# Gate/up FFN weight split: the low half of one chunk per strip formed by ScalarE negation and an accumulating GpSimd DMA

A Trainium2 kernel in raw Bass, reviewed for correctness before it was run.

## The reference

~~~python
import jax, jax.numpy as jnp
from jax import lax
import numpy as np
D_MODEL = 2048
BATCH = 1
SEQ = 256
DEPTH = 1
HEAD_DIM = 128
D_MIX = D_MODEL
N_MIX_HEADS = D_MIX // HEAD_DIM
N_GMLP_GROUPS = N_MIX_HEADS // 4
N_RET_HEADS = (N_MIX_HEADS - N_GMLP_GROUPS) // 2
N_MLA_HEADS = N_MIX_HEADS - N_GMLP_GROUPS - N_RET_HEADS
RET_WIDTH = N_RET_HEADS * HEAD_DIM
MLA_WIDTH = N_MLA_HEADS * HEAD_DIM
GMLP_WIDTH = N_GMLP_GROUPS * HEAD_DIM
Q_LORA_RANK = D_MODEL // 4
KV_LORA_RANK = 512
QK_NOPE_DIM = 128
QK_ROPE_DIM = 64
V_HEAD_DIM = HEAD_DIM
QK_HEAD_DIM = QK_NOPE_DIM + QK_ROPE_DIM
CHUNK = 128
BLOCK_Q = 128
D_FF = ((8 * D_MODEL // 3 + 255) // 256) * 256
ROPE_BASE = 10000.0
EPS = 1e-6
IN_SIZES = [RET_WIDTH, RET_WIDTH, RET_WIDTH, RET_WIDTH,
            Q_LORA_RANK, KV_LORA_RANK, QK_ROPE_DIM,
            GMLP_WIDTH, GMLP_WIDTH]
IN_SPLITS = [int(s) for s in np.cumsum(IN_SIZES)[:-1]]
D_IN = int(sum(IN_SIZES))
kernel_name = "hybrid_retention_mla_gmlp_swiglu"
def rms_norm(x, gain):
    xf = x.astype(jnp.float32)
    y = xf * lax.rsqrt(jnp.mean(xf * xf, axis=-1, keepdims=True) + EPS)
    return (y * gain.astype(jnp.float32)).astype(x.dtype)
def rope_tables(positions, dim):
    inv = 1.0 / (ROPE_BASE ** (jnp.arange(0, dim, 2, dtype=jnp.float32) / dim))
    ang = positions.astype(jnp.float32)[..., None] * inv
    return jnp.cos(ang)[:, :, None, :], jnp.sin(ang)[:, :, None, :]
def apply_rope(x, cos, sin):
    x1, x2 = jnp.split(x.astype(jnp.float32), 2, axis=-1)
    return jnp.concatenate([x1 * cos - x2 * sin, x2 * cos + x1 * sin], axis=-1).astype(x.dtype)
def retention(q, k, v):
    B, S, H, Dh = q.shape
    n = S // CHUNK
    log_gamma = jnp.log1p(-jnp.exp2(-5.0 - jnp.arange(H, dtype=jnp.float32)))
    idx = jnp.arange(CHUNK, dtype=jnp.float32)
    rel = idx[:, None] - idx[None, :]
    inner_decay = jnp.where(rel >= 0, jnp.exp(log_gamma[:, None, None] * jnp.maximum(rel, 0.0)), 0.0)
    q_decay = jnp.exp(log_gamma[None, :] * (idx[:, None] + 1.0))
    k_decay = jnp.exp(log_gamma[None, :] * (CHUNK - 1.0 - idx[:, None]))
    chunk_decay = jnp.exp(log_gamma * CHUNK)
    qc = q.reshape(B, n, CHUNK, H, Dh)
    kc = k.reshape(B, n, CHUNK, H, Dh) * (Dh ** -0.5)
    vc = v.reshape(B, n, CHUNK, H, Dh)
    scores = jnp.einsum('bnihd,bnjhd->bnhij', qc, kc) * inner_decay.astype(q.dtype)
    inner = jnp.einsum('bnhij,bnjhd->bnihd', scores, vc)
    kv = jnp.einsum('bnjhd,bnjhe->bnhde', kc * k_decay[:, :, None].astype(k.dtype), vc).astype(jnp.float32)
    def step(state, kv_n):
        return chunk_decay[None, :, None, None] * state + kv_n, state
    _, prev = lax.scan(step, jnp.zeros((B, H, Dh, Dh), jnp.float32), jnp.moveaxis(kv, 1, 0))
    prev = jnp.moveaxis(prev, 0, 1).astype(q.dtype)
    cross = jnp.einsum('bnihd,bnhde->bnihe', qc * q_decay[:, :, None].astype(q.dtype), prev)
    return (inner + cross).reshape(B, S, H, Dh)
def causal_block_attention(q, k, v):
    B, S, H, Dqk = q.shape
    Dv = v.shape[-1]
    nb = S // BLOCK_Q
    scale = Dqk ** -0.5
    qb = jnp.moveaxis(q.reshape(B, nb, BLOCK_Q, H, Dqk), 1, 0)
    k_pos = jnp.arange(S)
    def one_block(args):
        i, q_blk = args
        s = jnp.einsum('bqhd,bkhd->bhqk', q_blk, k).astype(jnp.float32) * scale
        q_pos = i * BLOCK_Q + jnp.arange(BLOCK_Q)
        s = jnp.where(k_pos[None, :] <= q_pos[:, None], s, -jnp.inf)
        p = jax.nn.softmax(s, axis=-1).astype(v.dtype)
        return jnp.einsum('bhqk,bkhd->bqhd', p, v)
    out = lax.map(one_block, (jnp.arange(nb), qb))
    return jnp.moveaxis(out, 0, 1).reshape(B, S, H, Dv)
def chunked_spatial_gating(u, v, v_gain, w_s, b_s):
    B, S, G, Dg = v.shape
    n = S // CHUNK
    v = rms_norm(v, v_gain.reshape(G, Dg))
    mask = jnp.tril(jnp.ones((CHUNK, CHUNK), dtype=bool))
    w = jnp.where(mask[None], w_s, 0.0).astype(v.dtype)
    vc = v.reshape(B, n, CHUNK, G, Dg)
    s = jnp.einsum('gts,bnsgc->bntgc', w, vc) + b_s.T[None, None, :, :, None].astype(v.dtype)
    return u * s.reshape(B, S, G, Dg)
def hybrid_layer(x, rope_ret, rope_mla, attn_norm, w_in, mla_q_norm, w_uq, mla_kv_norm, w_ukv,
                 gmlp_v_norm, gmlp_w_s, gmlp_b_s, mix_norm, w_out, ffn_norm, w_gate, w_up, w_down):
    B, S, _ = x.shape
    h = rms_norm(x, attn_norm)
    z = h @ w_in
    r_q, r_k, r_v, r_g, c_q, c_kv, k_pe, g_u, g_v = jnp.split(z, IN_SPLITS, axis=-1)
    cos_r, sin_r = rope_ret
    rq = apply_rope(r_q.reshape(B, S, N_RET_HEADS, HEAD_DIM), cos_r, sin_r)
    rk = apply_rope(r_k.reshape(B, S, N_RET_HEADS, HEAD_DIM), cos_r, sin_r)
    y_ret = retention(rq, rk, r_v.reshape(B, S, N_RET_HEADS, HEAD_DIM))
    cos_m, sin_m = rope_mla
    mq = (rms_norm(c_q, mla_q_norm) @ w_uq).reshape(B, S, N_MLA_HEADS, QK_HEAD_DIM)
    q_nope, q_pe = jnp.split(mq, [QK_NOPE_DIM], axis=-1)
    mq = jnp.concatenate([q_nope, apply_rope(q_pe, cos_m, sin_m)], axis=-1)
    mkv = (rms_norm(c_kv, mla_kv_norm) @ w_ukv).reshape(B, S, N_MLA_HEADS, QK_NOPE_DIM + V_HEAD_DIM)
    k_nope, mv = jnp.split(mkv, [QK_NOPE_DIM], axis=-1)
    k_pe = apply_rope(k_pe.reshape(B, S, 1, QK_ROPE_DIM), cos_m, sin_m)
    mk = jnp.concatenate([k_nope, jnp.broadcast_to(k_pe, (B, S, N_MLA_HEADS, QK_ROPE_DIM))], axis=-1)
    y_mla = causal_block_attention(mq, mk, mv)
    gu = jax.nn.gelu(g_u).reshape(B, S, N_GMLP_GROUPS, HEAD_DIM)
    gv = jax.nn.gelu(g_v).reshape(B, S, N_GMLP_GROUPS, HEAD_DIM)
    y_gm = chunked_spatial_gating(gu, gv, gmlp_v_norm, gmlp_w_s, gmlp_b_s)
    y = jnp.concatenate([y_ret, y_mla, y_gm], axis=2)
    y = rms_norm(y, mix_norm.reshape(N_MIX_HEADS, HEAD_DIM)).reshape(B, S, D_MIX)
    y = jnp.concatenate([y[..., :RET_WIDTH] * jax.nn.silu(r_g), y[..., RET_WIDTH:]], axis=-1)
    x = x + y @ w_out
    h = rms_norm(x, ffn_norm)
    return x + (jax.nn.silu(h @ w_gate) * (h @ w_up)) @ w_down
def setup_inputs(seed: int = 0) -> dict:
    key = jax.random.key(seed)
    ks = jax.random.split(key, 20)
    f32 = jnp.float32
    def w(k, shape, fan_in):
        return jax.random.normal(k, shape, f32) * (fan_in ** -0.5)
    def gain(k, shape):
        return 1.0 + 0.02 * jax.random.normal(k, shape, f32)
    L = DEPTH
    tri = jnp.tril(jnp.ones((CHUNK, CHUNK), f32))
    w_s = jax.random.normal(ks[10], (L, N_GMLP_GROUPS, CHUNK, CHUNK), f32) * (CHUNK ** -0.5) * tri
    return {
        "x": jax.random.normal(ks[0], (BATCH, SEQ, D_MODEL), f32),
        "positions": jnp.broadcast_to(jnp.arange(SEQ, dtype=jnp.int32), (BATCH, SEQ)),
        "attn_norm": gain(ks[1], (L, D_MODEL)),
        "w_in": w(ks[2], (L, D_MODEL, D_IN), D_MODEL),
        "mla_q_norm": gain(ks[3], (L, Q_LORA_RANK)),
        "w_uq": w(ks[4], (L, Q_LORA_RANK, N_MLA_HEADS * QK_HEAD_DIM), Q_LORA_RANK),
        "mla_kv_norm": gain(ks[5], (L, KV_LORA_RANK)),
        "w_ukv": w(ks[6], (L, KV_LORA_RANK, N_MLA_HEADS * (QK_NOPE_DIM + V_HEAD_DIM)), KV_LORA_RANK),
        "gmlp_v_norm": gain(ks[7], (L, GMLP_WIDTH)),
        "gmlp_w_s": w_s,
        "gmlp_b_s": 1.0 + 0.02 * jax.random.normal(ks[11], (L, N_GMLP_GROUPS, CHUNK), f32),
        "mix_norm": gain(ks[12], (L, D_MIX)),
        "w_out": w(ks[13], (L, D_MIX, D_MODEL), D_MIX),
        "ffn_norm": gain(ks[14], (L, D_MODEL)),
        "w_gate": w(ks[15], (L, D_MODEL, D_FF), D_MODEL),
        "w_up": w(ks[16], (L, D_MODEL, D_FF), D_MODEL),
        "w_down": w(ks[17], (L, D_FF, D_MODEL), D_FF),
        "final_norm": gain(ks[18], (D_MODEL,)),
    }
def reference(x, positions, attn_norm, w_in, mla_q_norm, w_uq, mla_kv_norm, w_ukv, gmlp_v_norm,
              gmlp_w_s, gmlp_b_s, mix_norm, w_out, ffn_norm, w_gate, w_up, w_down, final_norm):
    rope_ret = rope_tables(positions, HEAD_DIM)
    rope_mla = rope_tables(positions, QK_ROPE_DIM)
    for l in range(DEPTH):
        x = hybrid_layer(x, rope_ret, rope_mla, attn_norm[l], w_in[l], mla_q_norm[l], w_uq[l],
                         mla_kv_norm[l], w_ukv[l], gmlp_v_norm[l], gmlp_w_s[l], gmlp_b_s[l],
                         mix_norm[l], w_out[l], ffn_norm[l], w_gate[l], w_up[l], w_down[l])
    return rms_norm(x, final_norm)
_drawn_inputs = setup_inputs
def setup_inputs(seed=0):
    import zlib
    import numpy as np
    out = dict(_drawn_inputs(seed))
    spreads = {}
    factors = {'mla_q_norm': 6.444,
     'mla_kv_norm': 4.258,
     'gmlp_v_norm': 8.0,
     'gmlp_b_s': 8.0,
     'mix_norm': 4.099,
     'ffn_norm': 4.75,
     'final_norm': 2.828}
    for name, (base, spread) in spreads.items():
        noise = np.random.default_rng([zlib.crc32(name.encode()), seed]).standard_normal(out[name].shape)
        drawn = base * np.exp(spread * noise) if base else spread * noise
        out[name] = __import__('jax').numpy.asarray(drawn.astype(out[name].dtype))
    for name, factor in factors.items():
        out[name] = (out[name] * factor).astype(out[name].dtype)
    return out
~~~

## The kernel before

This version passed the check below.

Parts that the change does not touch are left out, as marked.

~~~python
from contextlib import ExitStack
import numpy as np
import concourse.bass as bass
from concourse import mybir
F32 = mybir.dt.float32
F32R = mybir.dt.float32r
I32 = mybir.dt.int32
ACT = mybir.ActivationFunctionType
ALU = mybir.AluOpType
AX = mybir.AxisListType
P = 128
TOK = 2
D = 2048
KT = D // P
COLS = 512
KC = 4
RING = 4
AHEAD = 3
RH, MH, GH = 6, 6, 4
QK = 192
PE_W = 64
D_FF = 5632
FS = D_FF // COLS
HKT = D_FF // P
EPS = 1e-6
G_ATTN, G_Q, G_KV, G_MIX, G_FFN, G_BS, G_ROWS = 0, 16, 20, 24, 40, 56, 60
C0 = 24
UQ0 = 36
UKV0 = 39
G0 = 42
O0 = 50
FF0 = 66
FB = KT // 2
DN0 = FF0 + FS * FB
N_CHUNKS = DN0 + HKT
SUMS = (0, 2, 4)
NS = len(SUMS)
ACT_OUT = 768
C_BASE, GU_BASE, GV_BASE = 3072, 4160, 4672
C_W = [512, 288, 288]
OUT_ORDER = [(0, 0), (1, 0), (0, 1), (1, 1), (0, 2), (1, 2), (0, 3), (1, 3)] + [
    (s, g) for s in (2, 3) for g in range(4)]
READERS = {"rt": "a", "rs": "v", "ro": "a", "cq": "av", "ck": "av", "pt": "a",
           "ms": "v", "ptr": "a", "mo": "a", "gs": "v", "yt": "av", "xt2": "av", "xs2": "a"}
UNITS = {}
X_PIECES = [(0, 2), (2, 4), (4, 8), (8, 12), (12, 16)]
def put(step, *units):
    UNITS.setdefault(step, []).extend(units)
RT0 = 26
for _s in range(RT0, RT0 + RH + 2):
    for _kind, _lag in (("ro", 2), ("rs", 1), ("rt", 0)):
        if 0 <= _s - RT0 - _lag < RH:
            put(_s, (_kind, _s - RT0 - _lag))
put(32, ("cq", 0), ("cq", 1))
put(37, ("ck", 0), ("ck", 1))
put(38, ("yt", 0))
put(39, ("yt", 1), ("yt", 2))
put(40, ("pt", 0), ("pt", 1))
MS0 = 42
# ... lines 60 to 69 left out
XS_SPLIT = {59: 0, 60: 1, 63: 2}
MID = 51
ORDER = [u for s in sorted(UNITS) for u in UNITS[s]]
INDEX = {u: n for n, u in enumerate(ORDER)}
def read_by(engine, n):
    return sum(engine in READERS[u[0]] for u in ORDER[:n + 1])
def build(nc, t):
    with ExitStack() as ctx:
# ... lines 78 to 80 left out
        def sem(name):
            return ctx.enter_context(nc.semaphore(name))
        K = 1024
# ... lines 84 to 145 left out
        SG = Z4 + 9 * K + 512
# ... lines 147 to 155 left out
        SM = H0 + 64 * K
# ... lines 157 to 160 left out
        S = at("stats", SM + 1664, [192])
# ... lines 162 to 183 left out
        ps = ctx.enter_context(nc.psum_tensor("ps", [P, 8, 512], F32))
        bank = [ps[:, i, :] for i in range(8)]
        def unit_bank(u):
            return bank[4 + INDEX[u] % 4]
        raw_in = [sem(f"raw_in{i}") for i in range(4)]
        half_in = [sem("half_in0"), sem("half_in1")]
        half_hi, half_lo, warm_set = sem("half_hi"), sem("half_lo"), sem("warm_set")
        hi_ready, lo_ready = sem("hi_ready"), sem("lo_ready")
        chunk_used = sem("chunk_used")
        xT_in = [sem(f"xT_in{i}") for i in range(4)]
        x_in = [sem("x_in0"), sem("x_in1")]
        xT_hi_made, xT_made = sem("xT_hi_made"), sem("xT_made")
        gains_in, ident_in, consts_in, causal_in, pos_in = (
            sem(n) for n in ("gains_in", "ident_in", "consts_in", "causal_in", "pos_in"))
        ws_in, vgain_in, fnorm_in = sem("ws_in"), sem("vgain_in"), sem("fnorm_in")
        eps_set = sem("eps_set")
        unit_filled = sem("unit_filled")
        unit_act, unit_dve = sem("unit_act"), sem("unit_dve")
        acc_done, acc_free = sem("acc_done"), sem("acc_free")
        first_free = sem("first_free")
        xs_filled, xs_sum, xs_hi, xs_made = sem("xs_filled"), sem("xs_sum"), sem("xs_hi"), sem("xs_made")
        sum_step, tops_hi = sem("sum_step"), sem("tops_hi")
        mix_done, mix_first, mix_step = sem("mix_done"), sem("mix_first"), sem("mix_step")
        part_done, mixed = sem("part_done"), sem("mixed")
        ffn_done, gate_set, hid_made = sem("ffn_done"), sem("gate_set"), sem("hid_made")
        turned, hid_kept = sem("turned"), sem("hid_kept")
        dx_split, dx_made = sem("dx_split"), sem("dx_made")
        res_done, res_added = sem("res_done"), sem("res_added")
        down_done = sem("down_done")
        proj_done, proj_free = sem("proj_done"), sem("proj_free")
        angles, sines, trig = sem("angles"), sem("sines"), sem("trig")
        pool_step, dve_step = sem("pool_step"), sem("dve_step")
        rotated, silu_g, ret_ready = sem("rotated"), sem("silu_g"), sem("ret_ready")
        cq_scaled, ck_scaled = sem("cq_scaled"), sem("ck_scaled")
        kpe_put, pe_rotated = sem("kpe_put"), sem("pe_rotated")
        masked, exped, inverted = sem("masked"), sem("exped"), sem("inverted")
        ws_masked, gv_ready, gm_sum = sem("ws_masked"), sem("gv_ready"), sem("gm_sum")
        mla_ready, gm_ready = sem("mla_ready"), sem("gm_ready")
        gained, scaled_act, scaled_dve = sem("gained"), sem("scaled_act"), sem("scaled_dve")
        table_set, out_done = sem("table_set"), sem("out_done")
        ACC_C, ACC_G, ACC_O = 10, 16, 20
        DONE_C, DONE_G, DONE_O = 6, 9, 11
        x_v = t["x"].rearrange("b (t p) c -> p (b t) c", p=P)
        xT_v = t["xT"].rearrange("(k p) n -> p k n", p=P)
# ... lines 228 to 237 left out
        def _(sp):
            def load(n, slot, src):
                sp.wait_ge(chunk_used, n - (RING - 1))
                k, c = src.shape[1], src.shape[2]
                sp.dma_start(raw[slot][:, 0:k, 0:c], src).then_inc(raw_in[slot], 16)
            for n in range(4):
                sp.dma_start(xT_raw[:, 4 * n:4 * n + 4, :], xT_v[:, 4 * n:4 * n + 4, :]).then_inc(xT_in[n], 16)
# ... lines 245 to 265 left out
            for n in range(O0, FF0):
                s, g = OUT_ORDER[n - O0]
                load(n, n % 4, w["w_out"][:, 4 * g:4 * g + 4, s * COLS:(s + 1) * COLS])
            def load_rows(n, slot, src):
                sp.wait_ge(chunk_used, n - (RING - 1))
                sp.dma_start(raw[slot][:].rearrange("p a b -> p (a b)").unsqueeze(1), src).then_inc(raw_in[slot], 16)
            with sp.Fori(0, FS) as i:
                for p in range(FB):
# ... lines 274 to 281 left out
        @block.gpsimd
        def _(pool):
            step = 0
            def then(ins):
                nonlocal step
                step += 1
                ins.then_inc(pool_step, 1)
                pool.wait_ge(pool_step, step)
            pool.wait_ge(consts_in, 32)
            pool.wait_ge(pos_in, 16)
            then(nc.gpsimd.tensor_copy(pos_f, pos_i[:]))
            for b in range(TOK):
# ... lines 294 to 298 left out
                rest -= c
            parts.append(float(np.float32(rest)))
            for unit in (2.0 ** 20, 2.0 ** 10, 1.0):
                magic = 1.5 * 2.0 ** 23 * unit
                then(nc.gpsimd.tensor_scalar(turns[:], ang[:], 1.0 / (2.0 * np.pi), magic, ALU.mult, ALU.add))
                then(nc.gpsimd.tensor_scalar(turns[:], turns[:], -magic, None, ALU.add))
                for c in parts:
                    then(nc.gpsimd.tensor_scalar(ang_t[:], turns[:], c, None, ALU.mult))
                    then(nc.gpsimd.tensor_tensor(ang[:], ang[:], ang_t[:], ALU.subtract))
            lim = float(np.nextafter(np.float32(np.pi), np.float32(0)))
            then(nc.gpsimd.tensor_scalar(ang[:], ang[:], lim, -lim, ALU.min, ALU.max))
            pool.sem_inc(angles, 1)
            pool.wait_ge(sines, 5)
            then(nc.gpsimd.tensor_tensor(turns[:], ang_t[:], ang_t[:], ALU.mult))
            for dst, src in ((cos_r[:, :, 0:64], turns[:, :, 0:64]), (cos_r[:, :, 64:128], turns[:, :, 0:64]),
                             (cos_m[:, :, 0:32], turns[:, :, 64:96]), (cos_m[:, :, 32:64], turns[:, :, 64:96])):
                then(nc.gpsimd.tensor_scalar(dst, src, -2.0, 1.0, ALU.mult, ALU.add))
            pool.sem_inc(trig, 1)
            pool.wait_ge(ws_in, 16)
            nc.gpsimd.affine_select(out=wsT, in_=wsT, compare_op=ALU.is_ge, fill=0.0, base=0,
                                    pattern=[[0, GH], [1, P]], channel_multiplier=-1).then_inc(ws_masked, 1)
        @block.scalar
        def _(act):
            def high(n, k=KC, c=COLS):
                act.wait_ge(raw_in[n % 4], 16 * (n // 4 + 1))
                nc.scalar.activation(w_hi[n % 4][:, 0:k, 0:c], raw[n % 4][:, 0:k, 0:c], ACT.Copy).then_inc(hi_ready, 1)
            def high_at(i, body, n, k=KC):
                act.wait_ge(raw_in[n % 4], i * (4 * body) + 16 * (n // 4 + 1))
                nc.scalar.activation(w_hi[n % 4][:, 0:k, :], raw[n % 4][:, 0:k, :], ACT.Copy).then_inc(hi_ready, 1)
            def unit(u):
                act.wait_ge(unit_filled, INDEX[u] + 1)
                return unit_bank(u)
            def split_hi(u, dst, gain):
                b, kt = unit(u), 2 * u[1]
                for k in (kt, kt + 1):
                    ins = nc.scalar.activation(dst[:, k, :], b[:, (k - kt) * 256:(k - kt + 1) * 256], ACT.Copy,
                                               scale=gcols[:, gain + k:gain + k + 1])
                ins.then_inc(unit_act, 1)
            def root(norm, n, width):
                act.wait_ge(norm.summed, n)
                nc.scalar.activation(norm.rms, norm.ss, ACT.Sqrt, bias=eps, scale=1.0 / width).then_inc(norm.rooted, 1)
            def sum_squares(norm, n, out, in_, accum):
                if n:
# ... lines 342 to 344 left out
            act.wait_ge(eps_set, 1)
            nc.scalar.activation(nx.rms[:, 0:1], eps, ACT.Copy).then_inc(table_set, 1)
            def split_x_hi(piece):
                k0, k1 = X_PIECES[piece]
# ... lines 349 to 352 left out
                ins.then_inc(xT_hi_made, 1)
            def high_half(n, half, landed, made):
                act.wait_ge(landed, 16)
                nc.scalar.activation(w_hi[n][:, half:half + 2, :], raw[n][:, half:half + 2, :], ACT.Copy).then_inc(made, 1)
            act.wait_ge(gains_in, 16)
            split_x_hi(0)
# ... lines 359 to 363 left out
            high_half(1, 2, raw_in[1], hi_ready)
            def evacuate(n, count, dsts, func=ACT.Copy, scale=None, banks=0, out=acc_free):
                act.wait_ge(acc_done, count + 1)
                for b, dst in enumerate(dsts):
                    if b:
                        act.wait_ge(chunk_used, n + 1)
                    nc.scalar.activation(dst, bank[banks + b][:, 0:dst.shape[-1]], func, scale=scale[:, b:b + 1]).then_inc(out, 1)
            split_x_hi(3)
            high(2)
# ... lines 373 to 391 left out
            with act.Fori(1, 6) as i:
# ... lines 393 to 395 left out
                nc.scalar.activation(z_ret[:, 0, bass.ds(i * COLS, COLS)], bank[0][:], ACT.Copy,
                                     scale=nx.r[:, 0:1]).then_inc(acc_free, 1)
                act.wait_ge(chunk_used, i * 4 + 4)
                nc.scalar.activation(z_ret[:, 1, bass.ds(i * COLS, COLS)], bank[1][:], ACT.Copy,
                                     scale=nx.r[:, 1:2]).then_inc(acc_free, 1)
                high_at(i, 4, 3 + AHEAD)
            for n in range(C0, UQ0):
# ... lines 403 to 407 left out
                if n == C0:
                    act.wait_ge(angles, 1)
                    for dst, src, scale in ((sin_r[:, :, 64:128], ang[:, :, 0:64], 1.0),
# ... lines 411 to 413 left out
                                            (ang_t[:], ang[:], 0.5)):
                        nc.scalar.activation(dst, src, ACT.Sin, scale=scale).then_inc(sines, 1)
                for u in UNITS.get(n, []):
                    kind, h = u
                    if kind == "rt":
                        nc.scalar.activation(qkT[:].rearrange("p a b -> p (a b)"), unit(u)[:], ACT.Copy).then_inc(unit_act, 1)
                    elif kind == "ro":
                        nc.scalar.activation(y_ret[:, :, h * P:(h + 1) * P],
                                             unit(u)[:, 0:256].rearrange("p (t d) -> p t d", t=TOK),
                                             ACT.Copy).then_inc(unit_act, 1)
                    elif kind == "cq":
                        split_hi(u, cqT_hi, G_Q)
# ... lines 426 to 442 left out
            for n in range(UQ0, G0):
                j, h = n - UQ0, 2 * ((n - UQ0) % 3)
                b0 = 2 * (n % 2)
                if n == UQ0:
                    for b in range(2):
                        nc.scalar.activation(pe[:, :, 6 + b, :], z_c[:, :, 2 * COLS:2 * COLS + PE_W], ACT.Copy).then_inc(kpe_put, 1)
                if n == UKV0:
                    act.wait_ge(kpe_put, 2)
# ... lines 451 to 456 left out
                if n < UKV0:
                    nc.scalar.activation(pe[:, :, h:h + 2, :],
                                         bank[b0 + 1][:, 0:256].rearrange("p (t a b) -> p t a b", t=TOK, a=2),
                                         ACT.Copy).then_inc(proj_free, 1)
                else:
                    nc.scalar.activation(v_mla[:, :, h * P:(h + 2) * P],
                                         bank[b0 + 1][:].rearrange("p (t d) -> p t d", t=TOK),
                                         ACT.Copy).then_inc(proj_free, 1)
                high(n + AHEAD, c=width(n + AHEAD))
                if n == 37:
# ... lines 467 to 469 left out
                for u in UNITS.get(n, []):
# ... lines 471 to 475 left out
                    elif kind == "pt":
                        nc.scalar.activation(peT[:, 2 * j:2 * j + 2, :].rearrange("p a b -> p (a b)"), unit(u)[:],
                                             ACT.Copy).then_inc(unit_act, 1)
            def split_pair_hi(u, b):
                pair = u[1]
                for j in range(2):
                    k = 2 * pair + j
                    ins = nc.scalar.activation(xp_hi[pair][:, j, :], b[:, j * 256:(j + 1) * 256], ACT.Copy,
                                               scale=gcols[:, G_FFN + k:G_FFN + k + 1])
                ins.then_inc(unit_act, 1)
            def fill_sums(u, b):
                pair, s = u[1], SUMS.index(u[1])
                if s:
                    act.wait_ge(xs_made, s)
                for j, blocks in ((0, xf[:, 0:2, :]), (1, xf[:, 2:4, :])):
                    k = 2 * pair + j
                    ins = nc.scalar.activation(blocks, b[:, j * 256:(j + 1) * 256].rearrange("p (t c) -> p t c", t=2),
                                               ACT.Copy, scale=gcols[:, G_FFN + k:G_FFN + k + 1])
                    if j == 0:
                        ins.then_inc(xs_filled, 1)
                ins.then_inc(unit_act, 1)
            def prep_hi(i, q):
                slot, p = (FF0 + q) % 4, q % FB
                act.wait_ge(raw_in[slot], i * (4 * FB) + 16 * ((FF0 + q) // 4 + 1))
                if p not in SUMS:
                    nc.scalar.activation(w_hi[slot][:], raw[slot][:], ACT.Copy).then_inc(hi_ready, 1)
                    return
                s, done = SUMS.index(p), SUMS.index(p) + NS * (q // FB)
                nc.scalar.activation(w_hi[slot][:, 1:4, :], raw[slot][:, 1:4, :], ACT.Copy).then_inc(hi_ready, 1)
                act.wait_ge(sum_step, i * (3 * NS) + 3 * (done + 1))
                nc.scalar.activation(t_hi[s % 2][:], t_sum[s % 2][:], ACT.Copy).then_inc(tops_hi, 1)
            x2_step = {55 + 1: 0, 57: 1, 61: 2, 65: 3}
            for n in range(G0, FF0):
                if n == G0 + 3:
                    act.wait_ge(pe_rotated, 1)
                    evacuate(n, DONE_G, [z_gv[:, b, :] for b in range(TOK)], ACT.Gelu_apprx_tanh, nx.r)
                if n == G0 + 7:
                    evacuate(n, DONE_G + 1, [z_gu[:, b, :] for b in range(TOK)], ACT.Gelu_apprx_tanh, nx.r)
                if n == O0:
                    root(nmla, 1, P)
                if n + AHEAD >= FF0:
                    prep_hi(0, n + AHEAD - FF0)
                elif n != MID:
                    high(n + AHEAD)
                if n in XS_SPLIT:
                    s = XS_SPLIT[n]
                    act.wait_ge(xs_sum, 3 * s + 3)
                    nc.scalar.activation(xp_hi[SUMS[s]][:], xf[:, 1:8, :], ACT.Copy).then_inc(xs_hi, 1)
                for u in UNITS.get(n, []):
                    kind, h = u
                    if kind == "ms":
                        act.wait_ge(masked, h + 1)
                        for b, cols in ((1, slice(0, 256)), (0, slice(256, 384))):
                            nc.scalar.activation(probs[:, cols], probs[:, cols], ACT.Exp, bias=nmax[:, b:b + 1],
                                                 scale=QK ** -0.5, accum_out=psums[:, b:b + 1]).then_inc(exped, 1)
                    elif kind == "ptr":
                        nc.scalar.activation(pT[:], unit(u)[:, 0:384], ACT.Copy).then_inc(unit_act, 1)
                    elif kind == "mo":
                        o = unit(u)
# ... lines 535 to 566 left out
            def keep_hidden(i, k):
                for u in range(2):
                    act.wait_ge(turned, i * 2 + (u - 1))
                    nc.scalar.activation(hid[:, bass.ds(i * 4 + (2 * u - 4), 2), :].rearrange("p a b -> p (a b)"),
                                         bank[3], ACT.Copy).then_inc(hid_kept, 1)
            def down_hi(i, k):
                n = DN0 + k
                act.wait_ge(raw_in[n % 4], i * 16 + 16 * (n // 4 + 1))
                nc.scalar.activation(w_hi[n % 4][:], raw[n % 4][:], ACT.Copy).then_inc(hi_ready, 1)
                act.wait_ge(hid_kept, 2 * FS if k >= HKT - 4 else 2 * FS - 2)
                nc.scalar.activation(dx_hi[k % 4][:], hid[:, bass.ds(i * 4 + k, 1), :].rearrange("p a b -> p (a b)"),
                                     ACT.Copy).then_inc(dx_split, 1)
            def ffn(i, first=False, last=False):
                for p in range(FB):
# ... lines 581 to 586 left out
                    if p == 4:
                        act.wait_ge(mix_done, i * 2 + 1)
                        if not first:
                            act.wait_ge(mixed, i * 2)
                        nc.scalar.activation(mix[:, 0, :], bank[4], ACT.Copy).then_inc(mix_first, 1)
                    if p == FB - 1:
                        if first:
                            act.wait_ge(nx2.ready, 1)
                        for b in range(TOK):
                            act.wait_ge(ffn_done, i * 3 + (2 * b + 1))
                            nc.scalar.activation(gate[:, b, :], bank[b], ACT.Silu,
                                                 scale=nx2.r[:, b:b + 1]).then_inc(gate_set, 1)
                    if last and p + AHEAD >= FB:
                        down_hi(0, p + AHEAD - FB)
# ... lines 601 to 608 left out
            for k in range(4):
                if k == 0:
                    keep_hidden(FS, k)
                    act.wait_ge(chunk_used, DN0)
                    act.dma_start(fnorm[:], t["final_norm"].partition_broadcast(P)).then_inc(fnorm_in, 16)
                down_hi(0, k + AHEAD)
# ... lines 615 to 619 left out
            for b in range(TOK):
# ... lines 621 to 627 left out
                nc.scalar.activation(nx3.rms[:, b:b + 1], nx3.ss[:, b:b + 1], ACT.Sqrt, bias=eps,
                                     scale=1.0 / D).then_inc(nx3.rooted, 1)
                act.wait_ge(nx3.ready, b + 1)
                act.wait_ge(gained, 4 * b + 4)
                cols = xin[:, b, 0:ACT_OUT]
                nc.scalar.activation(cols, cols, ACT.Copy, scale=nx3.r[:, b:b + 1]).then_inc(scaled_act, 1)
                act.wait_ge(scaled_act, b + 1)
                act.dma_start(out_v[:, b, 0:ACT_OUT], cols).then_inc(out_done, 16)
        @block.vector
        def _(dve):
# ... lines 638 to 663 left out
            def sum_heads(norm, squares_of, heads):
                dve.wait_ge(norm.squared, 1)
                nc.vector.tensor_reduce(norm.ss.rearrange("p (t h) -> p t h", t=TOK),
                                        squares_of.rearrange("p t (h d) -> p t h d", h=heads),
                                        AX.X, ALU.add).then_inc(norm.summed, 1)
            def invert(norm):
                dve.wait_ge(norm.rooted, 1)
# ... lines 671 to 678 left out
            def split_x_lo(piece):
# ... lines 680 to 685 left out
                ins.then_inc(xT_made, 1)
            def low_half(n, half, hi, made):
                dve.wait_ge(hi, n + 1)
                nc.vector.tensor_tensor(w_lo[n][:, half:half + 2, :], raw[n][:, half:half + 2, :],
                                        w_hi[n][:, half:half + 2, :].bitcast(F32), ALU.subtract).then_inc(made, 1)
            split_x_lo(0)
            low_half(0, 0, half_hi, half_lo)
# ... lines 693 to 709 left out
            for n in range(C0, UQ0):
# ... lines 711 to 720 left out
                if 0 <= h < RH:
# ... lines 722 to 734 left out
                    then(ins)
                    nc.vector.tensor_tensor(rot[:], rot[:], rot_t[:], ALU.add).then_inc(rotated, 1)
                if n == 30:
                    invert(ncq)
# ... lines 739 to 746 left out
            for n in range(UQ0, G0):
# ... lines 748 to 756 left out
                else:
                    dve.wait_ge(proj_free, 6)
                    dve.wait_ge(kpe_put, 2)
                    for b in range(TOK):
                        for half, other in ((0, 32), (32, 0)):
                            nc.vector.tensor_tensor(pe_t[:, b, :, half:half + 32], pe[:, b, :, other:other + 32],
                                                    sin_m[:, b, half:half + 32].unsqueeze(1).to_broadcast([P, 8, 32]), ALU.mult).then_inc(dve_step, 1)
                            step += 1
                    dve.wait_ge(dve_step, step)
                    for b in range(TOK):
                        ins = nc.vector.tensor_tensor(pe[:, b], pe[:, b], cos_m[:, b, :].unsqueeze(1).to_broadcast([P, 8, PE_W]), ALU.mult)
                    then(ins)
                    nc.vector.tensor_tensor(pe[:], pe[:], pe_t[:], ALU.add).then_inc(pe_rotated, 1)
                    low(n + AHEAD, c=width(n + AHEAD))
                for u in UNITS.get(n, []):
# ... lines 772 to 781 left out
                        out=xp_lo[pair][:, j, :], in0=b[:, j * 256:(j + 1) * 256],
                        scalar=gcols[:, G_FFN + k:G_FFN + k + 1], in1=xp_hi[pair][:, j, :].bitcast(F32),
                        op0=ALU.mult, op1=ALU.subtract)
                ins.then_inc(unit_dve, 1)
            def add_sums(u):
                s = SUMS.index(u[1])
                dve.wait_ge(unit_act, read_by("a", INDEX[u]))
                a21, a11, a12, a22 = (xf[:, j, :] for j in range(4))
                s1, n2, s3, s4 = (xf[:, j, :] for j in range(4, 8))
                nc.vector.tensor_tensor(s1, a22, a21, ALU.subtract).then_inc(xs_sum, 1)
                nc.vector.tensor_tensor(s3, a11, a21, ALU.subtract)
                dve.wait_ge(xs_sum, 3 * s + 1)
                nc.vector.tensor_tensor(n2, s1, a11, ALU.add).then_inc(xs_sum, 1)
                dve.wait_ge(xs_sum, 3 * s + 2)
                nc.vector.tensor_tensor(s4, a12, n2, ALU.subtract).then_inc(xs_sum, 1)
            def split_sums(s):
                dve.wait_ge(xs_hi, s + 1)
                nc.vector.tensor_tensor(xp_lo[SUMS[s]][:], xf[:, 1:8, :], xp_hi[SUMS[s]][:].bitcast(F32),
                                        ALU.subtract).then_inc(xs_made, 1)
            def prep_lo(i, q):
                n, slot, p = FF0 + q, (FF0 + q) % 4, q % FB
                if p not in SUMS:
                    dve.wait_ge(hi_ready, i * FB + (n + 1))
                    nc.vector.tensor_tensor(w_lo[slot][:], raw[slot][:], w_hi[slot][:].bitcast(F32),
                                            ALU.subtract).then_inc(lo_ready, 1)
                    return
                s, done = SUMS.index(p) % 2, SUMS.index(p) + NS * (q // FB)
                t1, t3, t2, t4 = (t_sum[s][:, j, :] for j in range(4))
                b12, b22, b21 = raw[slot][:, 0, :], raw[slot][:, 2, :], raw[slot][:, 3, :]
                dve.wait_ge(raw_in[slot], i * (4 * FB) + 16 * (n // 4 + 1))
                nc.vector.tensor_tensor(t_sum[s][:, 0:2, :], raw[slot][:, 1:3, :],
                                        b12.unsqueeze(1).to_broadcast([P, 2, COLS]), ALU.add).then_inc(sum_step, 1)
                dve.wait_ge(sum_step, i * (3 * NS) + (3 * done + 1))
                nc.vector.tensor_tensor(t2, t1, b22, ALU.add).then_inc(sum_step, 1)
                dve.wait_ge(sum_step, i * (3 * NS) + (3 * done + 2))
                nc.vector.tensor_tensor(t4, t2, b21, ALU.add).then_inc(sum_step, 1)
                dve.wait_ge(sum_step, i * (3 * NS) + (3 * done + 3))
                dve.wait_ge(hi_ready, i * FB + (n + 1))
                nc.vector.tensor_tensor(w_lo[slot][:, 1:4, :], raw[slot][:, 1:4, :], w_hi[slot][:, 1:4, :].bitcast(F32),
                                        ALU.subtract)
                dve.wait_ge(tops_hi, i * NS + (done + 1))
                nc.vector.tensor_tensor(t_lo[s][:], t_sum[s][:], t_hi[s][:].bitcast(F32),
                                        ALU.subtract).then_inc(lo_ready, 1)
            out_step = {56: 0, 57: 1, 61: 2, 65: 3}
            for n in range(G0, FF0):
                if n in out_step:
                    s = out_step[n]
                    dve.wait_ge(acc_done, DONE_O + s + 1)
                    for b in range(TOK):
                        if b:
                            dve.wait_ge(chunk_used, n + 1)
                        cols = xin[:, b, s * COLS:(s + 1) * COLS]
                        nc.vector.tensor_tensor(cols, bank[2 * (s % 2) + b][:], cols, ALU.add).then_inc(acc_free, 1)
                if n == O0:
                    invert(nmla)
# ... lines 837 to 847 left out
                for u in UNITS.get(n, []):
# ... lines 849 to 862 left out
                    elif kind == "gs":
# ... lines 864 to 866 left out
                        for j in range(2):
                            g = 2 * h + j
                            cols = z_gu[:, :, g * P:(g + 1) * P]
                            nc.vector.scalar_tensor_tensor(
                                out=cols, in0=b[:, j * 256:(j + 1) * 256].rearrange("p (t c) -> p t c", t=TOK),
                                scalar=gcols[:, G_BS + g:G_BS + g + 1], in1=cols, op0=ALU.add, op1=ALU.mult).then_inc(gm_sum, 1)
                        dve.wait_ge(gm_sum, 2 * h + 2)
                        dve.sem_inc(unit_dve, 1)
# ... lines 875 to 898 left out
            def mix_sums(i):
# ... lines 900 to 904 left out
                nc.vector.tensor_tensor(u3_u4, ps[:, 6:8, :], v.unsqueeze(1).to_broadcast([P, 2, COLS]),
                                        ALU.add).then_inc(mix_step, 1)
                dve.wait_ge(mix_step, i * 3 + 2)
                nc.vector.tensor_tensor(v, bank[7], mix[:, 1, :], ALU.add).then_inc(mix_step, 1)
            def mix_banks(i):
                for half, op in ((0, ALU.add), (1, ALU.subtract)):
                    if half == 0:
                        dve.wait_ge(part_done, i + 1)
                    else:
                        dve.wait_ge(chunk_used, i * FB + (FF0 + 6))
                        dve.wait_ge(mix_step, i * 3 + 3)
                    banks = ps[:, 2 * half:2 * half + 2, :]
                    nc.vector.tensor_tensor(banks, banks, mix[:, 2 * half:2 * half + 2, :], op).then_inc(mixed, 1)
            def down_lo(i, k):
                n = DN0 + k
                dve.wait_ge(hi_ready, i * 4 + (n + 1))
                nc.vector.tensor_tensor(w_lo[n % 4][:], raw[n % 4][:], w_hi[n % 4][:].bitcast(F32),
                                        ALU.subtract).then_inc(lo_ready, 1)
                dve.wait_ge(dx_split, i * 4 + (k + 1))
                nc.vector.tensor_tensor(dx_lo[k % 4][:], hid[:, bass.ds(i * 4 + k, 1), :].rearrange("p a b -> p (a b)"),
                                        dx_hi[k % 4][:].bitcast(F32), ALU.subtract).then_inc(dx_made, 1)
            def ffn(i, first=False, last=False):
                for p in range(FB):
# ... lines 928 to 935 left out
                    if p == FB - 1:
                        for b in range(TOK):
# ... lines 938 to 940 left out
                            else:
                                dve.wait_ge(chunk_used, i * FB + (FF0 + FB))
                            nc.vector.scalar_tensor_tensor(out=gate[:, b, :], in0=bank[2 + b],
                                                           scalar=nx2.r[:, b:b + 1], in1=gate[:, b, :],
# ... lines 945 to 991 left out
        def _(pe_):
# ... lines 993 to 1140 left out
            for n in range(UQ0, G0):
                j, b0 = n - UQ0, 2 * (n % 2)
                pe_.wait_ge(lo_ready, n + 1)
                if j < 2:
                    pe_.wait_ge(acc_free, ACC_G)
# ... lines 1146 to 1196 left out
            def late_unit(j):
# ... lines 1198 to 1200 left out
                else:
                    pe_.wait_ge(unit_dve, read_by("v", INDEX[UNITS[FF0][0]]))
                turn_x2(bank[3], u).then_inc(unit_filled, 1)
            def sums_chunk(i, p, first):
# ... lines 1205 to 1240 left out
                    if p == 1 and g == 1:
                        late_unit(1) if first else hidden_turn(i, 1)
                    if p == 1 and g == 3:
                        if first:
                            after(unit_dve, "v", UNITS[FF0][1])
                        else:
                            pe_.wait_ge(hid_kept, i * 2)
                    if p == 6 and g % 2 == 0:
                        pe_.wait_ge(mixed, i * 2 + (g // 2 + 1))
                    toks = slice(b * P, (b + 1) * P)
                    cols = (1, 3) if not up else (0, 2)
                    mm = group(bank[2 * up + b], [xp_hi[p][:, j, toks] for j in range(2)],
                               [xp_lo[p][:, j, toks] for j in range(2)], [w_hi[slot][:, j, :] for j in cols],
                               [w_lo[slot][:, j, :] for j in cols], p == 1 and g == 3, p in (5, FB - 1), resumed=p > 5)
                    if p == 5 and g == 1:
                        mm.then_inc(part_done, 1)
                    if p == FB - 1 and g < 3:
                        mm.then_inc(ffn_done, 1)
                mm.then_inc(chunk_used, 1)
            def ffn(i, first=False):
                for p in range(FB):
                    pe_.wait_ge(lo_ready, i * FB + (FF0 + p + 1))
                    if p in SUMS:
                        sums_chunk(i, p, first)
                    else:
                        plain_chunk(i, p, first)
                    if p == 0:
                        late_unit(0) if first else hidden_turn(i, 0)
            ffn(0, first=True)
            with pe_.Fori(1, FS) as i:
                ffn(i)
            def down_group(k, b, c, start=False, stop=False, resumed=True):
                slot, toks = (DN0 + k) % 4, slice(b * P, (b + 1) * P)
                return group(bank[4 - 4 * b + c], [dx_hi[k % 4][:, toks]], [dx_lo[k % 4][:, toks]],
                             [w_hi[slot][:, c, :]], [w_lo[slot][:, c, :]], start, stop, resumed)
            def down_ready(i, k):
                pe_.wait_ge(lo_ready, i * 4 + (DN0 + k + 1))
                pe_.wait_ge(dx_made, i * 4 + (k + 1))
            pe_.wait_ge(mix_step, 3 * FS)
            for k in range(2):
                down_ready(0, k)
                for c in range(4):
                    down_group(k, 0, c, start=k == 0, resumed=False)
                hidden_turn(FS, k)
                if k == 0:
                    pe_.wait_ge(hid_made, 2 * FS)
                    pe_.wait_ge(gate_set, 2 * FS)
                for c in range(3):
                    down_group(k, 1, c, start=k == 0, resumed=False)
            pe_.wait_ge(hid_kept, 2 * FS)
            for k in range(2):
                down_group(k, 1, 3, start=k == 0, resumed=False).then_inc(chunk_used, 1)
            for k in range(2, 4):
                down_ready(0, k)
                for b in range(TOK):
                    for c in range(4):
                        if k == 3 and b == 0:
                            pe_.wait_ge(res_added, c + 1)
# ... lines 1299 to 1342 left out
_INS = ["x", "positions", "w_in", "w_uq", "w_ukv", "gmlp_v_norm", "w_out", "w_down", "final_norm"]
_GAINS = ["attn_norm", "mla_q_norm", "mla_kv_norm", "mix_norm", "ffn_norm", "gmlp_b_s"]
def kernel(**inputs):
# ... lines 1346 to 1356 left out
    for name, a in [(n, inputs[n]) for n in _INS] + list(laid.items()) + list(consts().items()):
        a = np.ascontiguousarray(a)
        arrays[f"in_{name}"] = a
        t[name] = nc.dram_tensor(f"in_{name}", a.shape, mybir.dt.from_np(a.dtype), kind="ExternalInput").ap()
    t["out"] = nc.dram_tensor("out_0", (1, TOK * P, D), F32, kind="ExternalOutput").ap()
# ... lines 1362 to 1365 left out
~~~

## The change

VectorE forms the low part of every split weight chunk as `raw - w_hi`. For chunk 7 of each FFN strip this work moves off VectorE. ScalarE writes `-w_hi` into `w_lo` in two halves, and GpSimd adds the original weights from DRAM with an accumulating DMA. TensorE waits for that chunk on a new semaphore, `lo_added`, and the `lo_ready` counts drop to seven per strip.

~~~diff
--- before.py
+++ after.py
@@ -34,8 +34,10 @@
 DN0 = FF0 + FS * FB
 N_CHUNKS = DN0 + HKT
 SUMS = (0, 2, 4)
 NS = len(SUMS)
+BY_DMA = (7,)
+ND = FB - len(BY_DMA)
 ACT_OUT = 768
 C_BASE, GU_BASE, GV_BASE = 3072, 4160, 4672
 C_W = [512, 288, 288]
 OUT_ORDER = [(0, 0), (1, 0), (0, 1), (1, 1), (0, 2), (1, 2), (0, 3), (1, 3)] + [
@@ -202,8 +204,9 @@
         acc_done, acc_free = sem("acc_done"), sem("acc_free")
         first_free = sem("first_free")
         xs_filled, xs_sum, xs_hi, xs_made = sem("xs_filled"), sem("xs_sum"), sem("xs_hi"), sem("xs_made")
         sum_step, tops_hi = sem("sum_step"), sem("tops_hi")
+        negated, lo_added = sem("negated"), sem("lo_added")
         mix_done, mix_first, mix_step = sem("mix_done"), sem("mix_first"), sem("mix_step")
         part_done, mixed = sem("part_done"), sem("mixed")
         ffn_done, gate_set, hid_made = sem("ffn_done"), sem("gate_set"), sem("hid_made")
         turned, hid_kept = sem("turned"), sem("hid_kept")
@@ -316,8 +319,16 @@
             pool.sem_inc(trig, 1)
             pool.wait_ge(ws_in, 16)
             nc.gpsimd.affine_select(out=wsT, in_=wsT, compare_op=ALU.is_ge, fill=0.0, base=0,
                                     pattern=[[0, GH], [1, P]], channel_multiplier=-1).then_inc(ws_masked, 1)
+            for i in range(FS):
+                for j, p in enumerate(BY_DMA):
+                    slot, row = (FF0 + p) % 4, w_gu[:, i * FB + p, :]
+                    for half in range(2):
+                        pool.wait_ge(negated, 2 * (i * len(BY_DMA) + j) + half + 1)
+                        pool.dma_start(w_lo[slot][:, 2 * half:2 * half + 2, :].rearrange("p a b -> p (a b)"),
+                                       row[:, 2 * COLS * half:2 * COLS * (half + 1)],
+                                       accum_op=ALU.add).then_inc(lo_added, 16)
         @block.scalar
         def _(act):
             def high(n, k=KC, c=COLS):
                 act.wait_ge(raw_in[n % 4], 16 * (n // 4 + 1))
@@ -498,8 +509,13 @@
                 slot, p = (FF0 + q) % 4, q % FB
                 act.wait_ge(raw_in[slot], i * (4 * FB) + 16 * ((FF0 + q) // 4 + 1))
                 if p not in SUMS:
                     nc.scalar.activation(w_hi[slot][:], raw[slot][:], ACT.Copy).then_inc(hi_ready, 1)
+                    if p in BY_DMA:
+                        act.wait_ge(hi_ready, i * FB + (FF0 + q + 1))
+                        for half in (slice(0, 2), slice(2, 4)):
+                            nc.scalar.activation(w_lo[slot][:, half, :], w_hi[slot][:, half, :].bitcast(F32), ACT.Copy,
+                                                 scale=-1.0).then_inc(negated, 1)
                     return
                 s, done = SUMS.index(p), SUMS.index(p) + NS * (q // FB)
                 nc.scalar.activation(w_hi[slot][:, 1:4, :], raw[slot][:, 1:4, :], ACT.Copy).then_inc(hi_ready, 1)
                 act.wait_ge(sum_step, i * (3 * NS) + 3 * (done + 1))
@@ -799,8 +815,10 @@
                 nc.vector.tensor_tensor(xp_lo[SUMS[s]][:], xf[:, 1:8, :], xp_hi[SUMS[s]][:].bitcast(F32),
                                         ALU.subtract).then_inc(xs_made, 1)
             def prep_lo(i, q):
                 n, slot, p = FF0 + q, (FF0 + q) % 4, q % FB
+                if p in BY_DMA:
+                    return
                 if p not in SUMS:
                     dve.wait_ge(hi_ready, i * FB + (n + 1))
                     nc.vector.tensor_tensor(w_lo[slot][:], raw[slot][:], w_hi[slot][:].bitcast(F32),
                                             ALU.subtract).then_inc(lo_ready, 1)
@@ -1258,9 +1276,12 @@
                         mm.then_inc(ffn_done, 1)
                 mm.then_inc(chunk_used, 1)
             def ffn(i, first=False):
                 for p in range(FB):
-                    pe_.wait_ge(lo_ready, i * FB + (FF0 + p + 1))
+                    if p in BY_DMA:
+                        pe_.wait_ge(lo_added, i * (32 * len(BY_DMA)) + 32 * (BY_DMA.index(p) + 1))
+                    else:
+                        pe_.wait_ge(lo_ready, i * ND + (FF0 + sum(q not in BY_DMA for q in range(p + 1))))
                     if p in SUMS:
                         sums_chunk(i, p, first)
                     else:
                         plain_chunk(i, p, first)
@@ -1273,9 +1294,9 @@
                 slot, toks = (DN0 + k) % 4, slice(b * P, (b + 1) * P)
                 return group(bank[4 - 4 * b + c], [dx_hi[k % 4][:, toks]], [dx_lo[k % 4][:, toks]],
                              [w_hi[slot][:, c, :]], [w_lo[slot][:, c, :]], start, stop, resumed)
             def down_ready(i, k):
-                pe_.wait_ge(lo_ready, i * 4 + (DN0 + k + 1))
+                pe_.wait_ge(lo_ready, i * 4 + (FF0 + FS * ND + k + 1))
                 pe_.wait_ge(dx_made, i * 4 + (k + 1))
             pe_.wait_ge(mix_step, 3 * FS)
             for k in range(2):
                 down_ready(0, k)
~~~

## The check

The check is the build for the chip, then a run in the instruction-level simulator with its race detector on. The run must end, and the outputs must be finite and agree with the reference within bounds. The ways it can end:

A. it passes
B. a data race: two accesses to the same memory (SBUF, PSUM or DRAM) that nothing orders, a PSUM bank conflict among them
C. a semaphore race: a wait that different increments can meet, or an increment or clear that is not ordered with a wait and can change what the wait sees
D. deadlock or hang: instructions wait on each other for ever, whether the build finds the cycle, the simulator stops, or the run times out
E. NaN or inf turns up in an output or on the way
F. wrong values: finite, but they differ from the reference by more than the check allows
G. a read of memory that was never written or still holds another tile's data, or an access out of bounds
H. the build refuses the kernel: no space, an operand or instruction that the hardware rules do not allow, or a check of the builder such as low-precision accumulation
I. the chip stops the program with an error

## The review, before the run

**Write of `-w_hi` into `w_lo[slot]`.** The slot is (66+7)%4 = 1 on every trip, since FB = 8 is a multiple of 4. Its previous user is chunk 3 of the strip.
- ScalarE has passed `act.wait_ge(raw_in[slot], ...)`. SP issues that load only after `chunk_used >= n-3`, so chunk n-4 is finished on TensorE.
- The older VectorE write of this slot reaches TensorE through `lo_ready`, so it is ordered too.
- The read of the fresh `w_hi` follows ScalarE's own wait `i * FB + (FF0 + q + 1)`. That is the count VectorE's `prep_lo` already used for the chunk. Safe.

**ScalarE to the DMA.** `negated` rises by 2 per strip, from one engine in order. Pool waits for 2i+1 and 2i+2, which match the two halves. q = 7 occurs once per strip, at body p = 4 with AHEAD = 3, and the last strip includes it. That makes 22 increments for 22 DMAs. Accumulation therefore reads written bytes.

**DMA to TensorE.** Two DMAs add 16 each, and the wait is 32i + 32. Both may be in flight together, but only the full sum satisfies the wait. The next strip's pair cannot start before TensorE has passed this wait, because its `negated` depends on a later `chunk_used`. The kernel already shares a semaphore this way with `wait_ge(consts_in, 32)`.

**Ordering formerly carried by `lo_ready` for chunk 7.**
- `w_hi` reaches TensorE through `hi_ready`, `negated` and `lo_added`. ScalarE's read of `raw` is covered by the same chain before `chunk_used` frees the slot.
- VectorE's bank corrections are covered by the explicit `mixed` waits in chunk 6.
- `xp_lo[7]` is covered by the unit waits in chunk 1 of the first strip.
- The next user of slot 1 goes through `chunk_used`, SP, `raw_in`, ScalarE and `hi_ready`.

**Counts.** For p = 0..6, TensorE waits for 7i + 66 + p + 1, and VectorE now increments seven times per strip. The down phase starts at 66 + 77 = 143 and waits for 144 first, which is `FF0 + FS * ND + k + 1` at k = 0. `hi_ready` still counts eight per strip. `lo_added` ends at 352.

**Deadlock.** Pool's earlier work depends only on early semaphores. Its new waits depend on ScalarE, which depends on chunk 3's release. Nothing loops back through chunk 7.

**Indices and shapes.** Each half is [128, 1024] on both sides. Row `i * FB + p` fits SP's row-wise load of the same array, although the line that names `w_gu` is not shown.

**Least trusted place: `accum_op=ALU.add` into `w_lo`.** The tile looks like float32r, since `w_hi` is bitcast to F32 for arithmetic. The Trainium skill's "DMA: Bandwidth & Descriptors" says a float32r destination always casts, and that cast and accumulate both belong to GpSimd's software path. The issuing engine is therefore right.

It does not say that one transfer may do both. A builder rule on accumulate dtypes would refuse it.

The order of rounding also matters. Adding fp32 `raw` to `-w_hi` and then rounding gives the wanted low part. Rounding `raw` first gives zero, which loses the correction for one eighth of the gate/up contraction. That would be a small finite error against an unknown bound. The natural reading is to add first and round on the write.

**SBUF scratch.** No earlier Pool DMA is visible, and the buffers are placed by hand. The skill's SBUF page reserves 16 KiB per partition for software descriptors. Nothing shown places a buffer there, but the layout lines are partly hidden.

**Numerics otherwise.** Negating an already rounded value is exact, and `raw - w_hi` fits in fp32.

The synchronisation closes everywhere it can be traced. The remaining doubt is builder and cast semantics.

A 55%, B 5%, C 2%, D 2%, E 1%, F 12%, G 2%, H 20%, I 1%.

Forecast: A

## The result

The version passed the check. It also gave the right result on a Trainium2 chip.

## An earlier try

An earlier version of this change read memory that it had not written, or went out of bounds:

~~~text
RuntimeError: Attempt to read data for sbuf tensor w_lo1_54 (id: 11) accessed memory that's potentially conflicting with
  - raw1_50 (line 82, 
~~~

From that version to this one:

~~~diff
--- before.py
+++ after.py
@@ -319,19 +319,19 @@
             pool.sem_inc(trig, 1)
             pool.wait_ge(ws_in, 16)
             nc.gpsimd.affine_select(out=wsT, in_=wsT, compare_op=ALU.is_ge, fill=0.0, base=0,
                                     pattern=[[0, GH], [1, P]], channel_multiplier=-1).then_inc(ws_masked, 1)
             for i in range(FS):
                 for j, p in enumerate(BY_DMA):
                     slot, row = (FF0 + p) % 4, w_gu[:, i * FB + p, :]
                     for half in range(2):
                         pool.wait_ge(negated, 2 * (i * len(BY_DMA) + j) + half + 1)
-                        pool.dma_start(raw[slot][:, 2 * half:2 * half + 2, :].rearrange("p a b -> p (a b)"),
+                        pool.dma_start(w_lo[slot][:, 2 * half:2 * half + 2, :].rearrange("p a b -> p (a b)"),
                                        row[:, 2 * COLS * half:2 * COLS * (half + 1)],
                                        accum_op=ALU.add).then_inc(lo_added, 16)
         @block.scalar
         def _(act):
             def high(n, k=KC, c=COLS):
                 act.wait_ge(raw_in[n % 4], 16 * (n // 4 + 1))
                 nc.scalar.activation(w_hi[n % 4][:, 0:k, 0:c], raw[n % 4][:, 0:k, 0:c], ACT.Copy).then_inc(hi_ready, 1)
             def high_at(i, body, n, k=KC):
                 act.wait_ge(raw_in[n % 4], i * (4 * body) + 16 * (n // 4 + 1))
@@ -507,19 +507,19 @@
                 ins.then_inc(unit_act, 1)
             def prep_hi(i, q):
                 slot, p = (FF0 + q) % 4, q % FB
                 act.wait_ge(raw_in[slot], i * (4 * FB) + 16 * ((FF0 + q) // 4 + 1))
                 if p not in SUMS:
                     nc.scalar.activation(w_hi[slot][:], raw[slot][:], ACT.Copy).then_inc(hi_ready, 1)
                     if p in BY_DMA:
                         act.wait_ge(hi_ready, i * FB + (FF0 + q + 1))
                         for half in (slice(0, 2), slice(2, 4)):
-                            nc.scalar.activation(raw[slot][:, half, :], w_hi[slot][:, half, :].bitcast(F32), ACT.Copy,
+                            nc.scalar.activation(w_lo[slot][:, half, :], w_hi[slot][:, half, :].bitcast(F32), ACT.Copy,
                                                  scale=-1.0).then_inc(negated, 1)
                     return
                 s, done = SUMS.index(p), SUMS.index(p) + NS * (q // FB)
                 nc.scalar.activation(w_hi[slot][:, 1:4, :], raw[slot][:, 1:4, :], ACT.Copy).then_inc(hi_ready, 1)
                 act.wait_ge(sum_step, i * (3 * NS) + 3 * (done + 1))
                 nc.scalar.activation(t_hi[s % 2][:], t_sum[s % 2][:], ACT.Copy).then_inc(tops_hi, 1)
             x2_step = {55 + 1: 0, 57: 1, 61: 2, 65: 3}
             for n in range(G0, FF0):
                 if n == G0 + 3:
~~~

## Which parts matter

Each of these was run through the same check:

- the change without its part at lines 320 to 320 (from `@block.scalar`) of the kernel before: deadlocked ("DeadlockException: Deadlock detected! / simulate(): machine quiescent with 9 timeline(s) still parked — deadlock: /   core 0 I-1778: parked on SemWait { wait: SyncWait { sync_type: semaphore, id: 185, ant_name: Some("gate_set"), wait_mode: sem_ge_imm, wait_value: Some(1), wait_reg: None }, receive_overhead_ns: 11 }")
- the change without its part at lines 1262 to 1277 (from `pe_.wait_ge(lo_ready, i * FB + (FF0 + p + 1))`) of the kernel before: failed with a data race ("RaceCondition: Single-core race (core 0) / READ(w_lo1_54) without proper synchronization with prior op WRITE(w_lo1_54) that updates lo_added to 16, but this READ only waited on lo_added >= 0. The prior op is SDMA packets on SWDGE queue 0 (qPoolDynamic) engines 0,1,2,3,4,5,6,7,8,9,10,11,12,13,14,15 (#0 on engine 0). / Prior Instruction I-503 :  PL DMACopy wait:S[negated]>=1 out=[dt.float32r@w_lo1_54_set:[[2048, 128], [1, 1024]]] in=[dt.float32@in_w_gu_set+1835008:[[2048, 128], [1, 1024]]] queue=qPoolDynamic mode=Copy oob_is_err=True cce_op=AluOpType.add s")

## Why

**The two handles seem to share bytes.** The earlier try wrote `-w_hi` and the accumulated sum through `raw[slot]`, and a read through `w_lo` was refused: "Attempt to read data for sbuf tensor w_lo1_54 (id: 11) accessed memory that's potentially conflicting with - raw1_50". The reading that fits is that `w_lo[1]` lies on the bytes of `raw[1]`. It also explains why the weights are fetched again from DRAM: writing `-w_hi` destroys them. How far the two overlap is not shown, because the layout lines are left out. This version writes through `w_lo`, the handle that TensorE reads.

**ScalarE's overwrite.** Given that overlap, `act.wait_ge(hi_ready, i * FB + (FF0 + q + 1))` does two jobs. It makes `w_hi` complete before it is read back. It also finishes the activation that reads `raw[slot]` before the same engine overwrites those bytes. The earlier `raw_in` wait means that SP's load has landed. Dropping the `hi_ready` wait would leave no semaphore wait before either access (not run).

**VectorE stays away.** `if p in BY_DMA: return` removes its write to this slot and its `lo_ready` increment. Its older access, for chunk 3, reaches TensorE through `lo_ready`. SP reloads slot 1 only after `chunk_used` shows chunk 3 finished.

**The accumulating DMA.** The Trainium skill's "DMA: Bandwidth & Descriptors" warns that an accumulate reads its destination and writes it later, with nothing holding the bytes in between. Here the two halves are disjoint, `2 * half:2 * half + 2`. Each starts after its own `negated` count. SP's next load into the slot waits on `chunk_used`, which chunk 7 raises after TensorE has waited for the DMAs.

The printed instruction settles form and address. It has "dt.float32r@w_lo1_54_set" as output, "dt.float32@in_w_gu_set+1835008" as input and "cce_op=AluOpType.add". The offset is 7 * 128 * 2048, which is row 7. With "wait:S[negated]>=1" this is strip 0, half 0.

**DMA to TensorE.** The wait is `i * (32 * len(BY_DMA)) + 32 * (BY_DMA.index(p) + 1)`, so 32 per strip for two increments of 16. The run without this part decides that it is needed: "this READ only waited on lo_added >= 0". The old wait for strip 0, chunk 7 was `lo_ready >= 74`. Strip 0 now gives only 66 + 7 = 73, but chunk 0 of strip 1, prepared ahead, can supply the 74th. By these counts the missing increment lets TensorE through early at that point rather than stopping it. The shortfall grows by one per strip, so a run that went on should hang in a later strip (not reached).

**Pool's loop is the only source of `lo_added`.** Without it the run deadlocked, with an instruction parked on `gate_set` >= 1. In code order, TensorE comes to chunk 7 of the first strip and waits for `lo_added` 32, which nobody raises. Its `ffn_done` increments come after that wait. ScalarE waits for `ffn_done` before it raises `gate_set`, so the `gate_set` waiter stays parked. The other parked timelines are not printed.

**Counts afterwards.** `lo_ready` ends the strips at 66 + 77 = 143, and `FF0 + FS * ND + k + 1` first asks for 144. The old `DN0 + k + 1` would ask for 155 at k = 0, a count reached only after twelve down chunks are split, in a ring of four. That should hang (not run). `hi_ready` still rises eight times per strip, so its waits keep their numbers.

**Not settled.** The runs do not show whether the sum is rounded to float32r only after the add, or how near the error lies to the bound. They show that the result is within the check.

## On a chip

A simulator pass alone leaves open how the real DMA adds float32 data into a float32r destination and rounds it; the reported right result on a Trainium2 chip closes that for the result as a whole, though not bit by bit. Whether the change saves time is open, and nothing shown bears on it.

## The review in hindsight

The forecast was right. What it rested on was the trace of the `lo_ready` counts (seven per strip, 143 before the down phase) together with `lo_added` at 32 per strip. The runs with a part left out confirm that the new wait and Pool's loop are both necessary.

One gap: the review did not consider that `raw` and `w_lo` may share bytes. It credited ScalarE's `hi_ready` wait only with "The read of the fresh `w_hi`". The earlier try points to shared bytes; if so, the same wait also keeps the write of `-w_hi` off a `raw` that is still being read. The layout lines are left out, but there was a hint: the DMA fetches again from DRAM weights that SP had already loaded into `raw[slot]`.

The 20% for a builder refusal rested on the accumulate into float32r. The printed instruction shows that this form was built.

## What to carry to other kernels

When one producer in a counted stream moves to another engine, recompute every later wait on the old semaphore. A missing increment need not hang: a later trip's increment can fill it and turn the fault into a race, as the run with the old TensorE waits suggests. Where two handles may cover the same bytes, write through the handle that the consumer reads, and order the overwrite after the last read through the other handle. Before an accumulating DMA, see that the destination's earlier write is complete, and wait for the full completion count before anything reads or reuses those bytes.
